# A change to a kernel

A Trainium2 kernel in Tile. Each change is traced through the code before it is run; then its result is given, and at the end why.

## The inputs

From the reference program:

~~~python
D_MODEL = 2048
BATCH = 1
SEQ = 512
DEPTH = 1
DEC_BATCH = 8
DEC_SEQ = 1
PAST_LEN = 2048
PAGE_SIZE = 128
N_META = 16
HEAD_DIM = 64
N_Q_HEADS = 16
N_KV_HEADS = 4
Q_PER_KV = N_Q_HEADS // N_KV_HEADS
ATTN_WIDTH = N_Q_HEADS * HEAD_DIM
KV_WIDTH = N_KV_HEADS * HEAD_DIM
WINDOW = 128
BLOCK = 128
ROPE_THETA = 10000.0
SSM_WIDTH = D_MODEL // 2
SSM_GROUP = 16
N_SSM_GROUPS = SSM_WIDTH // SSM_GROUP
SSM_STATE = 64
EPS = 1e-6
Q_END = ATTN_WIDTH
K_END = Q_END + KV_WIDTH
V_END = K_END + KV_WIDTH
ZA_END = V_END + ATTN_WIDTH
U_END = ZA_END + SSM_WIDTH
ZS_END = U_END + SSM_WIDTH
GA_END = ZS_END + D_MODEL
IN_WIDTH = GA_END + D_MODEL
IN_SPLITS = (Q_END, K_END, V_END, ZA_END, U_END, ZS_END, GA_END)
kernel_name = "hybrid_swa_sink_s5_meta_decode_step"
~~~

The reference program's inputs, by name, type and shape:

~~~text
x_prompt: float32 [1, 512, 2048]
x_sample: float32 [8, 1, 2048]
cache_win_k: float32 [1, 8, 128, 4, 64]
cache_win_v: float32 [1, 8, 128, 4, 64]
cache_meta_k: float32 [1, 8, 16, 4, 64]
cache_meta_v: float32 [1, 8, 16, 4, 64]
state_ssm_re: float32 [1, 8, 64, 64]
state_ssm_im: float32 [1, 8, 64, 64]
meta_tokens: float32 [16, 2048]
norm_gain: float32 [1, 2048]
w_in: float32 [1, 2048, 8704]
q_norm_gain: float32 [1, 64]
k_norm_gain: float32 [1, 64]
sinks: float32 [1, 16]
a_re: float32 [1, 64, 64]
a_im: float32 [1, 64, 64]
log_dt: float32 [1, 64]
b_re: float32 [1, 64, 64, 16]
b_im: float32 [1, 64, 64, 16]
c_re: float32 [1, 64, 16, 64]
c_im: float32 [1, 64, 16, 64]
d_skip: float32 [1, 1024]
w_glu: float32 [1, 1024, 1024]
b_glu: float32 [1, 1024]
w_attn_out: float32 [1, 1024, 2048]
w_ssm_out: float32 [1, 1024, 2048]
w_out: float32 [1, 2048, 2048]
~~~

## The kernel

This version passes the check below. Parts that the changes do not touch are left out, as marked.

~~~python
import math
from contextlib import ExitStack
import numpy as np
import concourse.bass as bass
import concourse.tile as tile
from concourse import mybir
F32 = mybir.dt.float32
F32R = mybir.dt.float32r
I32 = mybir.dt.int32
AF = mybir.ActivationFunctionType
ALU = mybir.AluOpType
AX = mybir.AxisListType
# ... lines 13 to 16 left out
CH = 268
# ... lines 18 to 76 left out
    def tile(self, shape, dt, name=None):
        n = int(np.prod(shape[1:]))
        if name not in self.at:
            spot = self.spots.get(name)
            if spot:
                base, o = spot
                if base not in self.at:
                    self.at[base] = self.take(self.spots[base, "size"])
                self.at[name] = self.at[base][:, o:]
            else:
                self.at[name] = self.take(n)
        t = self.at[name][:, 0:n]
        return shaped(t if dt == F32 else t.bitcast(dt), shape[1:])
# ... lines 90 to 111 left out
def ssm_prep(nc, K, tmp, psum, dram, R, ident, a_prm, later):
# ... lines 113 to 199 left out
    def powers(tab, z, cnt, tag):
# ... lines 201 to 203 left out
        for i in range(3):
            nz = tmp.tile([P, 2, 32], F32, name=f"{tag}z{i}")
            cmul(v, tmp, nz, zs[-1], zs[-1][:, 0], zs[-1][:, 1], (32,), "c32_")
            zs.append(nz)
# ... lines 208 to 269 left out
def ssm_consts(nc, pool, dram, R, D, ub, a_bT, a_bN, a_cT, e32, d_skip, later, free):
# ... lines 271 to 287 left out
    def times(dst, src, x):
        nc.scalar.activation(out=dst, in_=src, func=AF.Copy, scale=x)
# ... lines 290 to 303 left out
    while not free():
# ... lines 305 to 311 left out
    r1 = pool.tile([P, 2, 512], F32, name="rt1", bufs=1)
    r2 = pool.tile([P, 2, 512], F32, name="rt2", bufs=1)
    v.tensor_tensor(out=r1, in0=B, in1=bc(f4[:, 0], 1, 2), op=ALU.mult)
    v.tensor_tensor(out=r2, in0=B, in1=bc(f4[:, 1], 1, 2), op=ALU.mult)
    v.tensor_tensor(out=B[:, 0], in0=r1[:, 0], in1=r2[:, 1], op=ALU.subtract)
    v.tensor_tensor(out=B[:, 1], in0=r1[:, 1], in1=r2[:, 0], op=ALU.add)
# ... lines 318 to 349 left out
    def outer(dst, i, j):
        v.tensor_tensor(out=dst, in0=bc(x[:, i], 3, 6), in1=bc(y[:, j], 2, 11), op=ALU.mult)
# ... lines 352 to 366 left out
def ssm_load(nc, U, uD):
    src = uD.rearrange("(a q) c -> q a c", a=4)
    for r in range(4):
        s, c = divmod(r, 2)
        rows, o = U[32 * r:32 * r + 32], c * CH
        nc.gpsimd.dma_start(out=rows[:, :, 12:8 + NC], in_=src[:, :, o + 8 + 128 * s:o + 136 + 128 * s])
        nc.gpsimd.dma_start(out=rows[:, :, 8:12], in_=src[:, :, o + 4 * s:o + 4 * s + 4])
    for rows, k in ((U[0:32], 0), (U[96:128], 8 + NC)):
        for c in range(2):
            nc.gpsimd.dma_start(out=rows[:, :, k + 4 * c:k + 4 * c + 4], in_=src[:, :, c * CH + 264:c * CH + CH])
def ssm_block(nc, pool, R, D, ub, y_out, later):
    v = nc.vector
    U, T = R["U"][ub % 2], R["T"][ub % 2]
# ... lines 380 to 465 left out
    dst = y_out.rearrange("(a q) c -> q a c", a=4)
    for r in range(4):
        s, c = divmod(r, 2)
        o = 260 * c + 128 * s
        nc.sync.dma_start(out=dst[:, :, o:o + 128], in_=ga[32 * r:32 * r + 32, :, 12:8 + NC])
    for c in range(2):
        nc.sync.dma_start(out=dst[:, :, 260 * c + 256:260 * c + 260], in_=ga[0:32, :, 4 * c:4 * c + 4])
    yield 0.8
NEG = -1.0e30
def rsqrt_dve(nc, pool, out, v_, shape, tag, end="t", iters=3):
    v = nc.vector
    t = pool.tile(shape, F32, name=tag + end)
    oi, vi = out.bitcast(I32), v_.bitcast(I32)
    v.tensor_scalar(out=oi, in0=vi, scalar1=1, scalar2=None, op0=ALU.arith_shift_right)
    v.tensor_scalar(out=oi, in0=oi, scalar1=-1.0, scalar2=1597463007.0, op0=ALU.mult, op1=ALU.add)
    for _ in range(iters):
        v.tensor_tensor(out=t, in0=v_, in1=out, op=ALU.mult)
        v.scalar_tensor_tensor(out=t, in0=t, scalar=-0.5, in1=out, op0=ALU.mult, op1=ALU.mult)
        v.scalar_tensor_tensor(out=out, in0=t, scalar=1.5, in1=out, op0=ALU.add, op1=ALU.mult)
def sample_heads(nc, pool, dram, smc, idn, raw, rk, rq, ps, later):
# ... lines 486 to 489 left out
    for c in range(2):
        cols = slice(4 * c, 4 * c + 4)
        src, swap = (raw[:, k, :, c, 264:268].rearrange("n p j -> p n j") for k in range(2))
        nc.gpsimd.dma_start(out=x[:, :, cols], in_=src)
        for bl in (slice(0, 2), slice(4, 12)):
            nc.gpsimd.dma_start(out=sw[:, bl, cols], in_=swap[:, bl])
        for e in range(2):
            half = slice(64 * e, 64 * e + 64)
            for dst, r, w in ((rb[half, 4:12, cols], rq, 260), (rb[half, 0:2, cols], rk, CH)):
                s = r[e::2, c * w + w - 4:c * w + w]
                nc.gpsimd.dma_start(out=dst, in_=s.unsqueeze(0).to_broadcast([64] + list(s.shape)))
# ... lines 501 to 503 left out
    for dst, bl, n in ((qs, slice(4, 12), 0), (kvs[:, 0:2], slice(0, 2), 2)):
        v.tensor_scalar(out=dst, in0=x[:, bl], scalar1=smc[:, n:n + 1], scalar2=smc[:, 4:5], op0=ALU.mult, op1=ALU.mult)
        v.tensor_scalar(out=sw[:, bl], in0=sw[:, bl], scalar1=smc[:, n + 1:n + 2], scalar2=smc[:, 5:6], op0=ALU.mult,
                        op1=ALU.mult)
        v.tensor_tensor(out=dst, in0=dst, in1=sw[:, bl], op=ALU.add)
        v.tensor_tensor(out=dst, in0=dst, in1=rb[:, bl], op=ALU.mult)
# ... lines 510 to 583 left out
class Attn:
# ... lines 585 to 629 left out
    def keys(self, k_out):
        nc, v = self.nc, self.nc.vector
        rows = [self.load(e, CH, lambda h: self.rk[2 * e + h]) for e in range(2)]
        yield None
        for e in range(2):
            sb = yield from self.rope(rows[e], CH, self.C["kg"], self.C["kgs"])
            nc.sync.dma_start(out=k_out[e], in_=sb)
            for h in range(2):
# ... lines 638 to 645 left out
                for dst, src in zip(tm(KH, own), (*T, M)):
                    nc.scalar.copy(out=dst, in_=src)
                for dst, src, hi in zip(tm(KL, own), (*T, M), tm(KH, own)):
                    v.tensor_tensor(out=dst, in0=src, in1=hi.bitcast(F32), op=ALU.subtract)
# ... lines 650 to 675 left out
    def queries(self, kv):
        nc, v = self.nc, self.nc.vector
        for j in range(2):
            sb = yield from self.rope(self.pre[j], 260, self.C["qg"], self.C["qgs"], True)
            for h in range(2):
                q = self.pool.tile([P, 4, P], F32R, name=f"QT{2 * j + h}", bufs=1)
                hi, lo = (slice(0, 64), slice(64, 128)) if h == 0 else (slice(64, 128), slice(0, 64))
                src = sb[hi]
                qv = q.rearrange("p b x -> p (b x)")
                nc.scalar.copy(out=qv[hi], in_=src)
                v.tensor_tensor(out=qv[lo], in0=src, in1=qv[hi].bitcast(F32), op=ALU.subtract)
# ... lines 687 to 723 left out
    def turn(self, kv, b, Pn, Pm):
# ... lines 725 to 735 left out
        if b:
            pp = pool.tile([P, 4, P], F32, name="pp", bufs=1)
            nc.scalar.copy(out=pp, in_=pt)
            parts.append((self.V[b - 1][:, 64 * kv:64 * kv + 64], pp))
# ... lines 740 to 755 left out
    def blocks(self, kv, last):
        for b in range(4):
# ... lines 758 to 771 left out
            if b == 0:
                while not self.gated(kv):
# ... lines 774 to 789 left out
    def sample(self, oD):
# ... lines 791 to 803 left out
        for e in range(2):
            part = slice(64 * e, 64 * e + 64)
            src = ps[part, 0, 0:128].rearrange("p (c j b e) -> p e b c j", c=2, j=4, e=2)[:, e]
            for c in range(2):
                v.scalar_tensor_tensor(out=self.oT[part, :, c, 256:260], in0=src[:, :, c], scalar=4.0, in1=zs[part, :, c],
# ... lines 809 to 829 left out
class Background:
    def __init__(self, tc, lanes=3):
        self.tc, self.after = tc, ()
        self.lanes = [[] for _ in range(lanes)]
        self.credit, self.fair, self.cap = 0.0, True, 3.0
    def add(self, gen, lane=0):
        self.lanes[lane].append(gen)
    def step(self, budget):
        self.credit = min(self.credit, self.cap) + budget
        ways = list(self.lanes)
        while any(ways) and self.credit > 0:
            for q in ways if self.fair else ways[:1]:
                if not q or self.credit <= 0:
                    continue
                try:
                    with ExitStack() as st:
                        for ins in self.after:
                            st.enter_context(self.tc.issue_after(ins))
                        cost = next(q[0])
                except StopIteration:
                    q.pop(0)
# ... lines 851 to 856 left out
    def drain(self):
        while any(self.lanes):
            self.step(1e6)
        self.credit = 0.0
class Stream:
# ... lines 862 to 879 left out
    def fill(self, n):
        while self.made < min(self.limit, self.i + n):
            self.make(self.made)
            self.made += 1
    def get(self, ahead=None):
        self.fill(1 + (self.ahead if ahead is None else ahead))
        self.i += 1
        return self.parts.pop(self.i - 1)
class Quads:
# ... lines 889 to 896 left out
    def load(self, upto):
        while self.loaded < min(upto, 4 * self.n):
# ... lines 899 to 909 left out
    def make(self, r):
        nc = self.nc
        q, s = divmod(r, 7)
        if self.LOADS[s] is not None:
            self.load(4 * q + self.LOADS[s] + 4)
        if r < 7 and self.fourth:
            s = (0, 1, 2, 5, 3, 4, 6)[s]
        t = self.raw[4 * q + self.SRC[s]]
        pool, bufs = (self.pool, 3) if r % (3 + self.mp) < 3 else (self.more, self.mp)
        hi = pool.tile([P, 8, P], F32R, name="whi", bufs=bufs)
        lo = pool.tile([P, 8, P], F32R, name="wlo", bufs=bufs)
        with self.tc.high_priority(offset=HIGH):
            for oi in self.SUMS[s]:
                if r < 7 and self.fourth and oi == (2, 0):
                    nc.gpsimd.dma_start(out=self.raw[2], in_=self.w[self.first], accum_op=ALU.add)
                    continue
                o, i = (self.raw[4 * q + j] for j in oi)
                nc.vector.tensor_tensor(out=o, in0=o, in1=i, op=ALU.add)
            nc.scalar.copy(out=hi, in_=t)
            nc.vector.tensor_tensor(out=lo, in0=t, in1=hi.bitcast(F32), op=ALU.subtract)
        self.parts[r] = hi, lo
    def upto(self, n):
        while self.made < min(7 * self.n, n):
            self.make(self.made)
            self.made += 1
    def get(self, ahead=3):
        self.upto(self.i + 1 + ahead)
        self.i += 1
        return self.parts.pop(self.i - 1)
def trunk(tc, A, O):
    nc = tc.nc
    v = nc.vector
    PS, DR = bass.MemoryType.PSUM, bass.MemoryType.DRAM
    st = ExitStack()
    ent = st.enter_context
    cst = ent(tc.tile_pool(name="cst", bufs=1))
    wp = ent(tc.tile_pool(name="wp", bufs=2))
    ev = ent(tc.tile_pool(name="ev", bufs=2))
    dram = ent(tc.tile_pool(name="dram", bufs=1, space=DR))
    auxc, mmc = (tc.tile_pool(name=n, bufs=b, space=PS) for n, b in (("auxp", 1), ("mmp", 2)))
    aux, mmp = auxc.__enter__(), mmc.__enter__()
    bg = Background(tc)
    bud, grain = [BUDGET], [4]
    ws = Stream(tc, nc, wp, A["w"])
    def const(name, pool=cst, dt=F32, bufs=None):
        t = pool.tile(list(A[name].shape), dt, name="k_" + name, bufs=bufs)
        nc.sync.dma_start(out=t, in_=A[name])
        return t
    R_ = cst.tile([P, 2, CH], F32, name="R")
    at = att = oT = orp = None
    gD = dram.tile([48, P, 520], F32, name="gD")
    yD = dram.tile([8, P, 520], F32, name="yD")
    warm = cst.tile([P, 1], F32, name="warm")
    nc.gpsimd.memset(warm, 0.0)
    nc.scalar.activation(out=warm, in_=warm, func=AF.Tanh)
    xn = tc.tile_pool(name="xn", bufs=1)
    xp = xn.__enter__()
    xh, xl = (xp.tile([P, 8, 3, CH], F32R, name=n) for n in ("xh", "xl"))
    quarter = {}
    def quarters():
        for t, n in ((xh, "xhq"), (xl, "xlq")):
            quarter[id(t)] = xp.tile([P, 8, CH], F32R, name=n)
    quarters()
    def xk(t, kt, c, w0):
        if (kt % 2, c) == (0, 1):
            return quarter[id(t)][:, kt // 2, w0:CH]
        return t[:, kt // 2, (0, 1 + c)[kt % 2], w0:CH]
    def xkeep(kt, src, c):
        g = gain[:, kt:kt + 1]
        if c is None and kt % 2:
            dst = [(t[:, kt // 2, 1:3] for t in (xh, xl))]
            src = [src]
        else:
            cs = range(2) if c is None else (c,)
            dst = [[xk(t, kt, c, 0) for t in (xh, xl)] for c in cs]
            src = [src[:, c] for c in cs] if len(cs) > 1 else [src]
        dst = [list(d) for d in dst]
        for (h, l), s in zip(dst, src):
            nc.scalar.activation(out=h, in_=s, func=AF.Copy, scale=g)
        yield
# ... lines 990 to 996 stand in the diff
        for h in range(n):
            wh, wl = ws.get()
            for k in range(8):
                kt = 8 * h + k
                first, last = kt == 0, kt == 8 * n - 1
                for (wt, xo, f, l) in ((wh, hi_of, first, False), (wh, lo_of, False, False), (wl, hi_of, False, last)):
                    for c in range(2):
                        m = nc.tensor.matmul(ps[:, c, 0:W], lhsT=wt[:, k], rhs=xo(kt, c), start=f, stop=l)
                if k % grain[0] == grain[0] - 1:
                    bg.last = m.ins
# ... lines 1007 to 1013 stand in the diff
    def mm_x(w0, **kw):
        return mm(2, lambda k, c: xk(xh, k, c, w0), lambda k, c: xk(xl, k, c, w0), w0, **kw)
    def flat(t):
        return t.rearrange("p c w -> p (c w)")
    def halves(t):
        return t.rearrange("p (c w) -> p c w", c=2)
    nx = 0
    def xblock(**kw):
        nonlocal nx
        i, nx = XORDER[nx], nx + 1
        ps = mm_x(8, **kw)
        with tc.high_priority(offset=HIGH):
            evac(i, ps)
    def evac(i, ps, z=None):
        z = z or ev.tile([P, 2, 260], F32, name="z")
        v.tensor_tensor(out=z, in0=ps, in1=R_[:, :, 8:CH], op=ALU.mult)
        if not 16 <= i < 32:
            nc.scalar.activation(out=z, in_=z, func=AF.Tanh, scale=0.5)
        else:
            t = ev.tile([P, 2, 260], F32, name="t")
            nc.scalar.activation(out=t, in_=z, func=AF.Tanh, scale=0.5)
            v.scalar_tensor_tensor(out=z, in0=t, scalar=1.0, in1=z, op0=ALU.add, op1=ALU.mult)
        nc.sync.dma_start(out=gD[i], in_=flat(z))
    with tc.tile_pool(name="xld", bufs=2, side="right") as xld:
        ones = xld.tile([P, P], F32, name="ones", bufs=1)
        v.memset(ones, 1.0)
        wt = aux.tile([P, 512], F32, name="tr")
        for _ in range(NWARM):
            nc.tensor.matmul(wt[:, 0:P], lhsT=ones, rhs=ones, start=True, stop=True)
        acc = xld.tile([P, 2, CH], F32, name="acc", bufs=1)
        def square(kt):
            sq = acc if kt == 0 else xld.tile([P, 2, CH], F32, name="xsq")
            nc.scalar.activation(out=sq, in_=xrs[kt], func=AF.Square)
            if kt:
                v.tensor_tensor(out=acc, in0=acc, in1=sq, op=ALU.add)
        def keep(i, ps):
            t = xld.tile([P, 2, CH], F32, name="xr", bufs=NXR)
            with tc.high_priority(offset=HIGH):
                nc.scalar.copy(out=t[:, :, 0:260], in_=ps)
            early.append((i, t[:, :, 0:260]))
        xrs, early = [], []
        NB0 = 3
        ps3 = [aux.tile([P, 2, 512], F32, name="aux")] + [mmp.tile([P, 2, 512], F32, name="mm") for _ in range(2)]
        gain = cst.tile([P, 16], F32, name="gain")
        pieces = {0: 1, 1: 1, 2: 2, 4: 4, 8: 4, 12: 4}
        for kt in range(16):
            xr = xld.tile([P, 2, CH], F32, name="xr", bufs=NXR)
            xrs.append(xr)
            nc.sync.dma_start(out=xr, in_=A["x"][:, kt])
            if kt == 0:
                nc.sync.dma_start(out=gain, in_=A["gain"])
            if kt % 8 == 0:
                first = ws.made
                w3 = [ws.tiles(first + j) if kt == 0 else ws.tiles(first + j, xld) for j in range(NB0)]
                ws.made = ws.i = first + NB0
            kp = xkeep(kt, xr, None)
            next(kp)
            for j in range(NB0):
                if kt in pieces:
                    ws.piece(first + j, w3[j], slice(kt % 8, kt % 8 + pieces[kt]))
            next(kp)
            for (_, wh, wl), ps in zip(w3, ps3):
                for (wt, xo, f, l) in ((wh, xh, kt == 0, False), (wh, xl, False, False), (wl, xh, False, kt == 15)):
                    for c in range(2):
                        nc.tensor.matmul(ps[:, c, 0:260], lhsT=wt[:, kt % 8], rhs=xk(xo, kt, c, 8), start=f, stop=l)
            if kt > 1:
                square(kt - 2)
        for j in (1, 2, 0):
            keep(j, ps3[j][:, :, 0:260])
        early.sort(key=lambda e: e[0])
        square(14)
        square(15)
        idn = const("idn")
        af = acc.rearrange("p c w -> p (c w)")
        rp = [aux.tile([P, 512], F32, name=n) for n in ("tr", "wg")]
        toks = [(i, 128 * i, min(128, 2 * CH - 128 * i)) for i in range(5)]
        var = xld.tile([P, 5], F32, name="var", bufs=1)
        rt = xld.tile([P, 5], F32, name="rt", bufs=1)
        v.memset(var, 1.0)
        for i, t0, n in toks:
            nc.tensor.matmul(rp[1][0:n, 32 + i:33 + i], lhsT=af[:, t0:t0 + n], rhs=ones[:, 0:1], start=True, stop=True)
        for sl, n in ((slice(0, 4), P), (slice(4, 5), 24)):
            v.tensor_scalar(out=var[0:n, sl], in0=rp[1][0:n, 32 + sl.start:32 + sl.stop], scalar1=1.0 / 2048, scalar2=1e-6,
                            op0=ALU.mult, op1=ALU.add)
        rsqrt_dve(nc, xld, rt, var, [P, 5], "rx")
        Rf = R_.rearrange("p c w -> p (c w)")
        for i, t0, n in toks:
            dg = xld.tile([P, P], F32, name="dg")
            v.tensor_scalar(out=dg[0:n, 0:n], in0=idn[0:n, 0:n], scalar1=rt[0:n, i:i + 1], scalar2=None, op0=ALU.mult)
            nc.tensor.matmul(rp[i // 4][:, t0 % 512:t0 % 512 + n], lhsT=ones[0:n], rhs=dg[0:n, 0:n], start=True, stop=True)
        v.tensor_copy(out=Rf[:, 0:512], in_=rp[0])
        v.tensor_copy(out=Rf[:, 512:536], in_=rp[1][:, 0:24])
        for i in range(NB0, NB0 + 2):
            keep(i, mm_x(8))
        for i, t in early:
            evac(XORDER[i], t)
        nx = NB0 + 2
    C = {"idn": idn}
    e32, dsk, bglu, smc = const("e32"), const("dsk"), const("bglu"), const("smc")
    sp, Ds = None, {}
    ready, done, uDs = -1, 0, {}
    def ssm_sets():
        nonlocal ready
        for ub in range(8):
            Ds[ub] = {}
            yield from ssm_consts(nc, sp, dram, S, Ds[ub], ub, A["bT"], A["bN"], A["cT"], e32, dsk,
                                  lambda: tc.issue_after(bg.last), lambda: ub - 2 not in Ds)
            ready = ub
    def load_u():
        for ub in sorted(uDs):
            if ub < done + 2:
                ssm_load(nc, S["U"][ub % 2], uDs.pop(ub))
    def ssm(ub):
        nonlocal done
        while ready < ub:
            yield None
        yield from ssm_block(nc, sp, S, Ds[ub], ub, yD[ub], lambda: tc.issue_after(bg.last))
        del Ds[ub]
        done = ub + 1
        load_u()
    rawD = dram.tile([12, 2, P, 2, CH], F32, name="rawD")
    skD, rkD = (dram.tile([4, 2 * CH], F32, name=n) for n in ("skD", "rkD"))
    sqD, rqD = (dram.tile([16, 520], F32, name=n) for n in ("sqD", "rqD"))
    C["sel"] = const("sel")
    sqs = []
    def heads(i):
        W = CH if i < 4 else 260
        ps = mm_x(CH - W)
        sb = ev.tile([P, 2, W], F32, name="z")
        with tc.high_priority(offset=HIGH):
            v.tensor_tensor(out=sb, in0=ps, in1=R_[:, :, CH - W:], op=ALU.mult)
        nc.sync.dma_start(out=rawD[i][0][:, :, CH - W:], in_=sb)
        if i in (2, 3):
            nc.sync.dma_start(out=O["v"][i - 2], in_=sb)
            return
        for q in range(4):
            b = 32 * (q ^ 1)
            nc.sync.dma_start(out=rawD[i][1][b:b + 32, :, CH - W:], in_=sb[32 * q:32 * q + 32])
        sq = ev.tile([P, 2, W], F32, name="t")
        nc.scalar.activation(out=sq, in_=sb, func=AF.Square)
        sqs.append(sq)
        def sums():
            if "ax" not in S:
                S["ax"] = aux.tile([P, 2, 512], F32, name="aux")
            ps = S["ax"][:, 1, P:]
            for c in range(2):
                for j in range(2):
                    o = 64 * j + 32 * c
                    nc.tensor.matmul(ps[o:o + 32, 0:W], lhsT=C["sel"], rhs=sqs[j][:, c], start=True, stop=True)
            sqs.clear()
            ss = ev.tile([P, W], F32, name="z")
            nc.scalar.copy(out=ss, in_=ps[:, 0:W])
            dst = skD if i < 4 else sqD[2 * (i - 5):2 * (i - 5) + 4]
            dst = dst.rearrange("(j h) (c w) -> j c h w", j=2, c=2)
            for j in range(2):
                nc.sync.dma_start(out=dst[j], in_=ss[64 * j:64 * j + 64:16])
# ... lines 1170 to 1183 stand in the diff
                                     lambda: tc.issue_after(bg.last))
        smp.extend(qk)
        smp.extend((yield from sample_weigh(nc, smpl, dram, *qk, A["ssk"], A["kc"], A["vc"], lambda: tc.issue_after(bg.last))))
    def product(bank, W, x, first, ps=range(8)):
        for p in ps:
            for (wt, e, f, l) in ((W[0], 0, True, False), (W[0], 1, False, False), (W[1], 0, False, True)):
                m = nc.tensor.matmul(bank, lhsT=wt[:, p], rhs=x(p, e), start=first and f and p == 0,
                                     stop=l and p == 7, skip_group_check=not first and len(ps) == 8)
        bg.last = m.ins
    def quad(qs, x, banks, y, done, late=False, step=lambda: None, last=None):
        a, b, c, d = banks
        first = ((b, 0), (d, 6), (c, 3), (b, 4))
        kept = (y[0][:, 0], 1.0), (y[1][:, 0], 1.0), (y[1][:, 1], -1.0)
        def keep3(n):
            with tc.high_priority(offset=HIGH):
                nc.scalar.activation(out=kept[n][0], in_=first[n][0], func=AF.Copy, scale=kept[n][1])
        W = [qs.get() for n in range(4)] if late else []
        early = [(first[n][0], W[n], x[first[n][1]]) for n in range(3)] + [(a, W[3], x[1])] if late else []
        for p in early:
            product(*p, True, range(7))
        for n, p in enumerate(early):
            product(*p, False, range(7, 8))
            if n < 3:
                keep3(n)
        for n, (bank, k) in enumerate(first):
            if late and n < 3:
                continue
            product(bank, qs.get(), x[k], n < 3)
            if n in (0, 2):
                keep3(n)
                if n:
                    keep3(1)
            step()
        product(c, qs.get(), x[2], False)
        with tc.high_priority(offset=HIGH):
            nc.scalar.copy(out=y[0][:, 1], in_=c)
            v.tensor_tensor(out=y[0][:, 1], in0=y[0][:, 1], in1=b, op=ALU.add)
        step()
        if not late:
            product(a, qs.get(), x[1], True)
        with tc.high_priority(offset=HIGH):
            v.tensor_tensor(out=y[0][:, 0], in0=y[0][:, 0], in1=a, op=ALU.add)
            done(0)
        step()
        if last:
            last[0]()
        product(b, qs.get(), x[5], False)
        with tc.high_priority(offset=HIGH):
            if last:
                last[1](b)
            else:
                v.tensor_tensor(out=y[1], in0=y[1], in1=bc(b, 1, 2), op=ALU.subtract)
                done(1)
        step()
    tauc = tc.tile_pool(name="tau", bufs=1, side="right")
    tau = tauc.__enter__()
    tbc = tc.tile_pool(name="tb", bufs=1, side="right")
    tb = tbc.__enter__()
    tt = [tau.tile([P, 2, 4, 260], F32R, name=f"tau{p}") for p in range(8)]
    def taus():
        xgs = []
        def load(p):
            if p < 8:
                xgs.append(tb.tile([P, 2, 2, CH], F32, name="xg", bufs=4))
                with tc.issue_after(bg.last):
                    nc.sync.dma_start(out=xgs[p], in_=A["x"][:, 2 * p:2 * p + 2])
        for p in range(3):
            load(p)
        yield 0.0
        for p in range(8):
            load(p + 3)
            xg = xgs[p]
            for k in range(2):
                nc.scalar.activation(out=xg[:, k], in_=xg[:, k], func=AF.Copy, scale=gain[:, 2 * p + k:2 * p + k + 1])
            T = tb.tile([P, 4, 260], F32, name="T", bufs=2)
            b = xg.rearrange("p k c w -> p (k c) w")[:, :, 8:CH]
            v.tensor_tensor(out=T[:, 0:3:2], in0=b[:, 0:4:3], in1=bc(b[:, 1], 1, 2), op=ALU.subtract)
            v.scalar_tensor_tensor(out=T[:, 1], in0=T[:, 0], scalar=-1.0, in1=b[:, 3], op0=ALU.mult, op1=ALU.subtract)
            v.tensor_tensor(out=T[:, 3], in0=T[:, 1], in1=b[:, 2], op=ALU.add)
            nc.scalar.copy(out=tt[p][:, 0], in_=T)
            yield 1.6
            v.tensor_tensor(out=tt[p][:, 1], in0=T, in1=tt[p][:, 0].bitcast(F32), op=ALU.subtract)
            yield 1.2
    bg.add(taus())
    qs = Quads(tc, nc, A["w"], ws.i + 2 * NA, NQ, wp, 3, 2)
    ws.limit = qs.first
    for i in range(NA):
        if i == NA - 1:
            bg.drain()
            tbc.__exit__(None, None, None)
            qrc = tc.tile_pool(name="qr", bufs=1, side="right")
            qs.more = qrc.__enter__()
            qs.load(3)
            xblock(after=lambda h: qs.upto(1 + h))
        else:
            xblock()
    mmc.__exit__(None, None, None)
    prc = tc.tile_pool(name="prf", bufs=1, space=PS)
    prp = prc.__enter__()
    def xpart(k, c):
        return lambda p, e: xk((xh, xl)[e], 2 * p + k, c, 8)
    xs = [xpart(0, 0), xpart(1, 0), xpart(1, 1)] + [lambda p, e, n=n: tt[p][:, e, n] for n in range(4)]
    S = {}
    flats = [xp.tile([P, 8 * CH], F32, name="work", tag=n) for n in ("xhq", "xlq")]
    bg.add(ssm_prep(nc, kept(flats[0][:, 0:NKEPT]), Places([flats[1], flats[0][:, NKEPT:]], spots()), aux, dram, S, C["idn"],
                    A["prm"], lambda: tc.issue_after(bg.last)))
    kD = dram.tile([P, NKEPT], F32, name="kept")
    def again():
        nc.gpsimd.dma_start(out=kD, in_=flats[0][:, 0:NKEPT])
        quarters()
        raw = [qs.more.tile([P, 8, P], F32, name="raw", bufs=3).rearrange("p k n -> p (k n)") for _ in range(3)]
        raw = [raw[n // 3][:, CH * (n % 3):CH * (n % 3) + CH] for n in range(8)]
        for n, r in enumerate(raw):
            nc.sync.dma_start(out=r, in_=A["x"][:, 2 * n, 1])
        yield 0.0
        yield None
        for n, r in enumerate(raw):
            list(xkeep(2 * n, r, 1))
            yield 0.5
    for q in range(NQ):
        if q == NQ - 1:
            bg.drain()
        y = [ev.tile([P, 2, 260], F32, name="zt"[q % 2]) for n in range(2)]
        banks = {k: prp.tile([P, 512], F32, name=f"pr{(q + n) % 4}")[:, 0:260] for n, k in enumerate("bdca")}
        if q == 0:
            banks["b"] = aux.tile([P, 2, 512], F32, name="aux")[:, 0, 0:260]
        i0, nx, nst = nx, nx + 2, 0
        def step():
            nonlocal nst
            nst += 1
            if (q, nst) == (NQ - 1, 3):
                bg.add(again())
            bg.step(GBUDGET if q < NQ - 1 else 1.2)
            if q == NQ - 1:
                if nst == 1:
                    ws.i = ws.made = qs.first + 4 * NQ
                    ws.limit = NUNIT
                if nst > 4:
                    ws.fill(nst - 4)
        quad(qs, xs, [banks[k] for k in "abcd"], y, lambda n: evac(XORDER[i0 + n], y[n], y[n]), step=step)
    prc.__exit__(None, None, None)
    mmc = tc.tile_pool(name="mmp", bufs=2, space=PS)
    mmp = mmc.__enter__()
    qrc.__exit__(None, None, None)
    tauc.__exit__(None, None, None)
    bg.drain()
    smplc = tc.tile_pool(name="smpl", bufs=2)
    smpl = smplc.__enter__()
    scst = tc.tile_pool(name="scst", bufs=1, side="right")
    sc = scst.__enter__()
    kt_ = sc.tile([P, NKEPT], F32, name="kept")
    nc.sync.dma_start(out=kt_, in_=kD)
    S.update(kept(kt_))
    for n_, (kind, n) in enumerate(ORDER1):
        kw = {} if n_ else dict(pool=aux, name="aux")
        if kind == "x":
            xblock(**kw)
            continue
# ... lines 1342 to 1348 stand in the diff
            sp = spool.__enter__()
            S["T"] = [sp.tile([P, 4, P], F32, name="T") for _ in range(2)]
            S["U"] = [sp.tile([P, 4, 16 + NC], F32, name="U") for _ in range(2)]
            for T, U in zip(S["T"], S["U"]):
                for t in (T[32:64, :, 0:32], T[64:128, :, 0:64], T[96:128, :, 64:96], U[32:64, :, 0:8], U[64:128, :, 0:8],
                          U[0:64, :, 8 + NC:], U[64:96, :, 8 + NC:]):
                    nc.gpsimd.memset(t, 0.0)
            S["H"] = sp.tile([P, 4, 2, 9 + NC], F32, name="H", bufs=1)
            S["d0"] = [sp.tile([P, 8, L], F32, name="d0") for _ in range(2)]
            for t in (S["H"][:, :, :, 8], *(d[:, :, 0] for d in S["d0"])):
                nc.gpsimd.memset(t, 0.0)
            S["ax"] = S.get("ax") or aux.tile([P, 2, 512], F32, name="aux")
            S["bu"] = [aux.tile([P, 512], F32, name=n) for n in ("tr", "wg")] + [S["ax"][:, 0]]
            S["kp"] = S["ax"][:, 1, 0:P]
            bg.add(ssm_states(nc, sc, sp, S, A["h0"]), lane=1)
            bg.add(ssm_sets(), lane=1)
            grain[0] = GRAIN
        ps = mm_x(0, **kw)
        uf = sp.tile([P, 2, CH], F32, name="uf", bufs=1)
        with tc.high_priority(offset=HIGH):
            v.tensor_tensor(out=uf, in0=ps, in1=R_, op=ALU.mult)
        uD = dram.tile([P, 2 * CH], F32, name="uD", bufs=8)
        nc.gpsimd.dma_start(out=uD, in_=flat(uf))
        uDs[n] = uD
        load_u()
        bg.add(ssm(n))
    def attention():
        nonlocal at, att, oT, orp
        while not normed:
            yield None
        nc.sync.dma_start(out=O["pst"], in_=S["pst"])
        nc.sync.dma_start(out=O["sst"], in_=S["sst"])
        spool.__exit__(None, None, None)
        scst.__exit__(None, None, None)
        orp = ent(tc.tile_pool(name="orp", bufs=1, side="right"))
        oT = orp.tile([P, 8, 2, 260], F32, name="oT")
        att = tc.tile_pool(name="att", bufs=2, side="right")
        ap = att.__enter__()
        attc = const("attc", ap, bufs=1)
        C["cos"], C["sin"] = (attc[:, CH * 2 * n:CH * 2 * n + 2 * CH].rearrange("p (c w) -> p c w", c=2) for n in range(2))
        o = 4 * CH
        for nm, n in ATTC:
            C[nm] = attc[:, o:o + n]
            o += n
        C["mprev"] = C["mprev"].bitcast(I32)
        C["bd64"] = C["bd64"][0:64]
        nc.scalar.activation(out=C["sink"], in_=C["sink"], func=AF.Copy, scale=8.0)
        C["neg"] = ap.tile([P, 1], F32, name="neg", bufs=1)
        nc.gpsimd.memset(C["neg"], NEG)
        at = Attn(nc, ap, aux, dram, C, oT, gD[24:32], rawD, rkD, rqD, lambda: tc.issue_after(bg.last))
        vals = [at.values(e) for e in range(2)]
        keys = at.keys(O["k"])
        for g in (*vals, keys):
            next(g)
        yield None
        for g in vals:
            yield from g
        yield from keys
        at.gated = lambda kv: max(XORDER.index(24 + 2 * kv + n) for n in range(2)) < nx
        at.load_q(0)
        grain[0] = 4
        yield None
        for kv in range(4):
            if kv == 0:
                for _ in range(NLOAD):
                    yield None
            yield from at.queries(kv)
            while not smp:
                yield None
            if kv == 0:
                for _ in range(NDELAY):
                    yield None
            yield from at.blocks(kv, kv == 3)
        while len(smp) < 3:
            yield None
        yield from at.sample(smp[2])
        yield from attended()
    bg.fair, bg.cap = False, 2.0
    bud[0] = BUDGET2
    bg.add(attention())
# ... lines 1429 to 1434 left out
    def split(src, hi, lo):
        nc.scalar.copy(out=hi, in_=src)
        v.tensor_tensor(out=lo, in0=src, in1=hi.bitcast(F32), op=ALU.subtract)
    def attended():
        nonlocal late
        for i, (cache, out) in enumerate((("wk", "s_win_k"), ("wv", "s_win_v"))):
            with tc.issue_after(smp[3]):
# ... lines 1442 to 1452 left out
    while nx < 47:
        xblock()
    ps = mmp.tile([P, 2, 512], F32, name="mm")
    w2 = [ws.get(), ws.get(1)]
# ... lines 1457 to 1475 left out
    for b in range(8):
        yr = ev.tile([P, 520], F32, name="t")
        zr = ev.tile([P, 520], F32, name="z")
# ... lines 1479 to 1482 left out
        with tc.high_priority(offset=HIGH):
            t = ev.tile([P, 2, 260], F32, name="t")
# ... lines 1485 to 1489 left out
    for i in range(16):
        gs = ev.tile([P, 2, 260], F32, name="t")
        nc.sync.dma_start(out=flat(gs), in_=gD[i])
        ps = mm(1, part(Y2), part(Y2[8:]), 8)
        with tc.high_priority(offset=HIGH):
            z = ev.tile([P, 2, 260], F32, name="z")
            v.scalar_tensor_tensor(out=z, in0=gs, scalar=1.0, in1=ps, op0=ALU.add, op1=ALU.mult)
            nc.sync.dma_start(out=sD[i], in_=flat(z))
    bg.drain()
# ... lines 1499 to 1505 left out
    for i in range(16):
        p = i // 2
        ga = ev.tile([P, 2, 260], F32, name="t")
        nc.sync.dma_start(out=flat(ga), in_=gD[32 + i])
        sd = ev.tile([P, 2, 260], F32, name="z")
# ... lines 1511 to 1518 left out
        with tc.high_priority(offset=HIGH):
# ... lines 1520 to 1524 left out
            cb.append(c)
# ... lines 1526 to 1538 left out
    for j in range(0, 16, 2):
        xr, y = [], []
        for n in range(2):
            xr.append(ev.tile([P, 2, 260], F32, name="t"))
            nc.sync.dma_start(out=xr[n], in_=A["x"][:, j + n, :, 8:CH])
            y.append(ev.tile([P, 2, 260], F32, name="z"))
# ... lines 1545 to 1552 left out
        def finish(b):
            for c in range(2):
                v.scalar_tensor_tensor(out=y[1][:, c], in0=b, scalar=-1.0 / 16, in1=y[1][:, c], op0=ALU.mult, op1=ALU.add)
                nc.sync.dma_start(out=O["y"][j + 1][:, 260 * c:260 * c + 260], in_=y[1][:, c])
        quad(qs, [lambda p, e, n=n: cb[p][:, e, n] for n in range(7)], [banks[k] for k in "abcd"], y, done, late=j == 0,
             last=(ready, finish))
# ... lines 1559 to 1586 left out
def _layout(i):
# ... lines 1588 to 1610 left out
    parts = [np.stack([x.pop(0) for _ in range(3)], 1).reshape(6, P, 1024)] + [x.pop(0) for _ in range(n0 - 3)]
    parts.append(quads(xw[:, n0:n0 + 2 * NQ].reshape(2048, 256 * NQ)))
    del x[:2 * NQ]
    heads = np.concatenate([k, va, q])
    for kind, n in ORDER1:
        parts.append(x.pop(0) if kind == "x" else (u if kind == "u" else heads)[2 * n:2 * n + 2])
# ... lines 1617 to 1629 left out
    h["attc"] = cc(np.concatenate([h.pop(nm).reshape(P, 2 * CH) for nm in ("cos", "sin")] + [h.pop(nm) for nm, _ in ATTC], 1))
# ... lines 1631 to 1657 left out
def _results(r):
# ... lines 1659 to 1664 left out
    for nm in "kv":
        a = np.zeros((536, 256), np.float32)
        a[cols] = r[nm].reshape(256, 2 * CH).T
        kv.append(a.reshape(536, 4, 64))
# ... lines 1669 to 1676 left out
def kernel(**inputs):
# ... lines 1678 to 1681 left out
    A, O = {}, {}
    for k, a in arrays.items():
        A[k] = nc.dram_tensor("in_" + k, a.shape, mybir.dt.from_np(a.dtype), kind="ExternalInput").ap()
# ... lines 1685 to 1690 left out
~~~

## The check

Each version is built for the chip and then run in the instruction-level simulator with its race detector on. The run must end, and the outputs must be finite and agree with the reference within bounds. A version can fail by a data race, a semaphore race, a deadlock, NaN or inf, wrong values, a read of memory that it has not written, or a refusal by the build. The simulator fills memory that was never written with NaN and refuses most reads of bytes that still belong to an earlier tile. Tile gives a tile its slot at its first write; tiles of one tag take their slots in the order in which the code first writes them, while other ready work may be reordered; a deadlock over slots is found when the kernel is built.

## Change 1, to the kernel above

~~~diff
--- before.py
+++ after.py
@@ -990,7 +990,7 @@
         for (h, l), s in zip(dst, src):
             v.scalar_tensor_tensor(out=l, in0=s, scalar=g, in1=h.bitcast(F32), op0=ALU.mult, op1=ALU.subtract)
         yield
-    pend, normed = [], []
+    pend, then, normed = [], [], []
     def mm(n, hi_of, lo_of, w0, budget=None, after=None, pool=None, name=None):
         ps = pool.tile([P, 2, 512], F32, name=name) if pool else mmp.tile([P, 2, 512], F32, name="mm")
         W = CH - w0
@@ -1007,7 +1007,12 @@
                     bg.after = (ws.dve,) if at is not None else ()
                     bg.step((bud[0] if budget is None else budget) * grain[0] / 8)
             while pend and h == 0:
-                pend.pop(0)()
+                then.append(pend.pop(0)())
+            while then and h == 1:
+                f = then.pop(0)
+                if f:
+                    with tc.issue_after(ws.dve):
+                        f()
             if after:
                 after(h)
         return ps[:, :, 0:W]
@@ -1170,14 +1175,19 @@
         if i % 2:
             pend.append(sums)
     def head_norms():
+        flat2 = lambda t, n: t.rearrange("a b -> (a b)").rearrange("(p n) -> p n", n=n)
+        rows = []
         for src, dst, p, n in ((skD, rkD, 67, 32), (sqD, rqD, P, 65)):
-            r1 = ev.tile([p, n], F32, name="z")
-            r2 = ev.tile([p, n], F32, name="z")
-            flat2 = lambda t: t.rearrange("a b -> (a b)").rearrange("(p n) -> p n", n=n)
-            nc.sync.dma_start(out=r1, in_=flat2(src))
-            v.tensor_scalar(out=r1, in0=r1, scalar1=1.0 / 64, scalar2=1e-6, op0=ALU.mult, op1=ALU.add)
-            rsqrt_dve(nc, ev, r2, r1, [p, n], "t", "")
-            nc.sync.dma_start(out=flat2(dst), in_=r2)
+            rows.append((ev.tile([p, n], F32, name="t"), dst, p, n))
+            nc.sync.dma_start(out=rows[-1][0], in_=flat2(src, n))
+        def finish():
+            for r1, dst, p, n in rows:
+                r2 = ev.tile([p, n], F32, name="z")
+                v.tensor_scalar(out=r1, in0=r1, scalar1=1.0 / 64, scalar2=1e-6, op0=ALU.mult, op1=ALU.add)
+                rsqrt_dve(nc, ev, r2, r1, [p, n], "z", "")
+                nc.sync.dma_start(out=flat2(dst, n), in_=r2)
+            normed.append(1)
+        return finish
     smp = []
     def samples():
         qk = yield from sample_heads(nc, smpl, dram, smc, C["idn"], rawD, rkD, rqD, S["ax"][:, 1, P:],
@@ -1342,7 +1352,7 @@
         if kind == "h":
             heads(n)
             if n == 11:
-                pend.extend((head_norms, lambda: bg.add(samples(), lane=2), lambda: normed.append(1)))
+                pend.extend((head_norms, lambda: bg.add(samples(), lane=2)))
             continue
         if sp is None:
             spool = tc.tile_pool(name="ssm", bufs=2, side="right")
~~~

### Trace

1. The diff, hunk by hunk.
 - Hunk 1 adds a Python list, `then`, beside `pend` and `normed`.
 - Hunk 2, in `mm`: each popped `pend` entry's return value goes into `then` at `h == 0`. At `h == 1` the non-None values are called under `tc.issue_after(ws.dve)`.
 - Hunk 3 splits `head_norms`. The loads of `skD` and `sqD` into two `ev` tiles of tag "t" stay in the first half. The arithmetic, the writes of `rkD` and `rqD`, and `normed.append(1)` move into `finish`. The scratch tag of `rsqrt_dve` becomes "z" instead of "tt"/"t"-derived naming.
 - Hunk 4 drops the separate `normed` lambda. `samples()` is still added by the second `pend` entry.

2. Shapes. `flat2(skD, 32)`: 4 × 2·268 = 2144 = 67 × 32. `flat2(sqD, 65)`: 16 × 520 = 8320 = 128 × 65. `rkD` is `[4, 2 * CH]` and `rqD` is `[16, 520]`, so the stores have the same counts. `n` is now a parameter of `flat2`, so the closure does not keep a stale `n`; `finish` unpacks `r1, dst, p, n` from `rows` on each trip. This closes.

3. Scratch tag. Before, `"t" + ""` gave tag "t"; now `"z" + ""` gives tag "z". Tag "z" in `ev` has 2 slots. Trip 1 of `finish` first writes `r2` (through `oi`), then the scratch `t`: two slots. Trip 2 writes a new `r2`, which takes trip 1's scratch slot, whose last reader is the final `scalar_tensor_tensor` of trip 1. The second scratch takes the slot of trip 1's `r2`, freed once trip 1's store has read it. Each release depends only on work written earlier, so there is no cycle.

4. Tag "t", 2 slots. `heads(11)` writes its `sq` in "t", and the pair in `sqs` is read by `sums`, which precedes `head_norms` in `pend`. `rows` then takes both slots at the two load DMAs. Does anything first write a third "t" before `finish`? `finish` runs at `h == 1` of the same `mm` call, because `mm_x` passes `n = 2`. `evac` for that unit comes after `mm` returns. The printed SSM and sample calls are given `sp` and `smpl`, not `ev`. No slot deadlock follows from the printed lines.

5. Are the operands of `finish` legal? All are SBUF F32 tiles on VectorE, and the pointer-free immediates match the earlier code. The loads are SP DMAs. `issue_after(ws.dve)` adds an ordering edge to an earlier DVE instruction. `ws.dve` is assigned in omitted lines, but is used the same way for `bg.after`. Nothing printed refuses it.

6. Contents of the lists after `heads(11)`. `i % 2` is true, so `pend` is `[sums]`, then `head_norms` and the lambda are appended. In the next `mm`, after the `h = 0` k-loop, three calls happen in one `while`: `sums()` gives None, `head_norms()` gives `finish`, and `bg.add(samples(), lane=2)` gives None. `then` is `[None, finish, None]`. `samples` is therefore in lane 2 while `finish` has not been traced.

7. What runs between those calls and `finish`? The `while then and h == 1` stands after the `k` loop of `h = 1`. Inside that loop stands `bg.step((bud[0] ...) * grain[0] / 8)`, reached when `k % grain[0] == grain[0] - 1`. With grain 4 this happens at `k = 3` and `k = 7`; with a grain of 8, at `k = 7`. So at least one background step is traced before `finish`, for any grain dividing 8. `GRAIN` is left out.

8. Can that step reach lane 2? `bg.fair` is True until after the ORDER1 loop, and while it is, `for q in ways` visits all lanes as long as credit is positive; after it only `ways[:1]` is taken at a time. Lane 0 and lane 1 may have SSM work. `ORDER1`, the costs and lines 851 to 856 are left out, so starvation of lane 2 is not excluded. The line `S["ax"] = S.get("ax") or ...` allows for `sums` running before the first "u". In that case `bg.drain()` has emptied the lanes and no `ssm(n)` has been added before the heads; lane 0 is empty at this point if the unit following them is "x" or the first "u". Credit is topped up on each step to `min(self.credit, self.cap) + budget`, which favours lane 2 being reached.

9. What does the first `next` of `samples` do? `samples` goes straight into `sample_heads`, with no test of `normed`. Its lines 486 to 489 are left out and might hold a yield. The printed block then issues, with no yield in between, `nc.gpsimd.dma_start(out=dst, in_=s.unsqueeze(0).to_broadcast(...))` with `s = r[e::2, ...]` for `r` in `rq` and `rk`. Those are `rqD` and `rkD`.

10. Who wrote `rkD` and `rqD` at that point? The only printed writer is `nc.sync.dma_start(out=flat2(dst, n), in_=r2)`, now inside `finish`. `rawD` is complete, but `rkD` and `rqD` have no earlier write. Does Tile's dependency tracking help? It follows accesses in the order traced: a read traced before the write gets no read-after-write edge on it. The semaphore that the Trainium skill's DMA page requires between a DMA and one that reads its output would therefore not exist.

11. Could `normed` protect it? It is tested in `attention`, which is added only after the ORDER1 loop. `attention` passes `rkD` and `rqD` to `Attn` after `while not normed`, so moving the append into `finish` protects that reader. `samples` has no such gate; previously it was protected only because `head_norms` had traced its stores before `bg.add(samples())`.

12. Weighing. Slots, shapes and scratch tags close. What remains is the step at `h = 1` that can start `samples` before `finish`. It would broadcast scales from `rqD` and `rkD` while they have never been written. This is fixed by trace order, not by timing, provided lane 2 gets a turn; omitted lane costs or a leading yield could still delay it. The likeliest first failure is the read of unwritten DRAM tiles, with NaN in the sample heads as its other face.

Verdict before the run: it reads memory that it has not written, or goes out of bounds (chance of passing: 36 in 100).

### Result

The version produced NaN or inf.

~~~text
NonfiniteError: rqD_918 has 2048 nan elements, 100%
~~~

## Trying a fix

Steps 6 to 10 found this fault. `rqD_918` is `rqD`, read first; 2048 is one broadcast in `sample_heads`, 64 partitions by 8 heads by 4 columns, all unwritten. A repair must queue `samples()` after `finish`; returning the `bg.add` into `then` keeps the split.

~~~diff
--- before.py
+++ after.py
@@ -1353,5 +1353,5 @@
             heads(n)
             if n == 11:
-                pend.extend((head_norms, lambda: bg.add(samples(), lane=2)))
+                pend.extend((head_norms, lambda: lambda: bg.add(samples(), lane=2)))
             continue
         if sp is None:
~~~

`then` becomes None, `finish`, then the `bg.add`, all called in that order at `h == 1`. The stores to `rkD` and `rqD` are thus traced before any step can start `samples`, so its reads get their edges. `bg.add` issues nothing under `issue_after`. The lane starts later by half a unit, which may shift left-out work; a slot deadlock through `ws.dve` or the shared tags "t" and "z" is the remaining, smaller risk. Chance of passing: 86 in 100.

The patched version passed the check.

The run confirms the order: with `samples()` queued behind `finish`, the check passes; the patched version was not run on a chip. "all called in that order" is false of None, which `if f:` skips. The patch cures the fault and keeps the split, giving up only background steps of `samples` inside that `h == 1` pass. "must queue" is too strict: with `normed.append(1)` in `finish`, a `while not normed` gate at the head of `samples` would also trace the reads after the stores. That repair was not run.

## Why change 1 failed

Tile derives dependencies from the traced order. A read traced before the store is ordered as a write after a read, so nothing makes the read wait for the data. Before the change, `head_norms` traced both stores before `samples` was added.

A chip would be harmed too (not run): the program itself scales the sample heads by whatever lay in DRAM.

The trace in hindsight. The trace reached the real cause: steps 7, 9 and 10 decided it. It ranked the unwritten read first and named NaN in the sample heads as its other face; the message reports NaN, but in `rqD` as it is read.

Step 1 is false in "instead of "tt"/"t"-derived naming": `tag + end` was `"t" + ""`, tag "t", as step 3 says. Step 10's "`rawD` is complete" is too broad: for 2 and 3 `heads` returns before it writes `rawD[i][1]`. The printed swap reads of `sample_heads` skip those two.

Step 8 rested on the left-out `ORDER1` and lane costs, and step 9 on the unseen start of `sample_heads`; the failing result and the pass of the patched version, which changes only when `samples` is queued, bear out that lane 2 had a turn and reached the reads. They do not show that lane 0 was empty: the `S.get("ax")` line of step 8 only allows for some `sums` before the first "u" and does not show that the one after `heads(11)` comes there. No run showed a second fault.

To carry over. When a function that stores data is split so that its second half runs later, check that every read of that data is still traced after the deferred stores, either because its consumer is queued after them or because it waits on a flag set after them. This includes reads in background generators that a step between the two halves can start.
